# A change to a kernel

A Trainium2 kernel in raw Bass. Each change is traced through the code before it is run; then its result is given, and at the end why.

## The inputs

From the reference program:

~~~python
D_MODEL = 1024
BATCH = 1
SEQ = 512
DEPTH = 2
DEC_BATCH = 8
DEC_SEQ = 16
PAST_LEN = 256
CHUNK = 64
Q_BLOCK = 128
EPS = 1e-6
FOX_HEADS = 6
FOX_DIM = 64
FOX_W = FOX_HEADS * FOX_DIM
DSA_HEADS = 4
DSA_DIM = 64
DSA_W = DSA_HEADS * DSA_DIM
IDX_HEADS = 8
IDX_DIM = 32
TOPK_MAX = 256
MLA_HEADS = 6
MLA_Q_LORA = 256
MLA_KV_LORA = 128
MLA_NOPE = 64
MLA_ROPE = 32
MLA_V = 64
MLA_W = MLA_HEADS * MLA_V
ROPE_THETA = 10000.0
REL_BUCKETS = 32
REL_MAX_DIST = 128
D_FF = -(-8 * D_MODEL // (3 * 256)) * 256
IN_SPLITS = (FOX_W, FOX_W, FOX_W, FOX_HEADS,
             DSA_W, DSA_DIM, DSA_DIM, IDX_HEADS * IDX_DIM, IDX_DIM, IDX_HEADS,
             MLA_Q_LORA, MLA_KV_LORA, MLA_ROPE)
D_IN = sum(IN_SPLITS)
kernel_name = 'hybrid_streaming_encoder_step'
~~~

The reference program's inputs, by name, type and shape:

~~~text
x_prompt: float32 [1, 512, 1024]
x_sample: float32 [8, 16, 1024]
cache_fox_k: float32 [2, 8, 256, 6, 64]
cache_fox_v: float32 [2, 8, 256, 6, 64]
cache_fox_logf: float32 [2, 8, 256, 6]
cache_dsa_k: float32 [2, 8, 256, 64]
cache_dsa_v: float32 [2, 8, 256, 64]
cache_idx_k: float32 [2, 8, 256, 32]
cache_mla_ckv: float32 [2, 8, 256, 128]
cache_mla_kpe: float32 [2, 8, 256, 32]
rel_bias: float32 [32, 4]
norm_mix: float32 [2, 1024]
w_in: float32 [2, 1024, 2254]
fox_gq: float32 [2, 64]
fox_gk: float32 [2, 64]
fox_bf: float32 [2, 6]
dsa_gq: float32 [2, 64]
dsa_gk: float32 [2, 64]
idx_gk: float32 [2, 32]
mla_gqa: float32 [2, 256]
mla_wqb: float32 [2, 256, 576]
mla_gqn: float32 [2, 64]
mla_gqr: float32 [2, 32]
mla_gkv: float32 [2, 128]
mla_gkr: float32 [2, 32]
mla_wkvb: float32 [2, 128, 768]
mla_gkn: float32 [2, 64]
w_fox_out: float32 [2, 384, 1024]
w_dsa_out: float32 [2, 256, 1024]
w_mla_out: float32 [2, 384, 1024]
w_gate: float32 [2, 1024, 3072]
w_o: float32 [2, 1024, 1024]
norm_ffn: float32 [2, 1024]
w_ffn_in: float32 [2, 1024, 5632]
w_ffn_out: float32 [2, 2816, 1024]
~~~

## The kernel

This version passes the check below. Parts that the changes do not touch are left out, as marked.

~~~python
from contextlib import ExitStack
import concourse.bass as bass
from concourse import mybir
F32 = mybir.dt.float32
F32R = mybir.dt.float32r
BF16 = mybir.dt.bfloat16
ALU = mybir.AluOpType
ACT = mybir.ActivationFunctionType
AX = mybir.AxisListType
P = 128
D, DEPTH, SEQ, DECB, DECT, PAST = 1024, 2, 512, 8, 16, 256
FH, DH, MH, IH = 6, 4, 6, 8
HD, IDM, ROPE = 64, 32, 32
QL, KVL = 256, 128
DFF = 2816
TT = (SEQ + DECB * DECT) // P
PT_TILES = SEQ // P
NTOK = TT * P
HALF = NTOK // 2
KD = D // P
# ... lines 21 to 27 left out
GROUPS = [(1158, 384), (1542, 296), (0, 384), (384, 384), (768, 390), (1838, 416)]
FF_GROUPS = [8, 8, 6]
C_IN = 0
C_GATE = C_IN + 4 * len(GROUPS)
C_OUTS = C_GATE + 3 * KD
C_O = C_OUTS + KD
C_FF = C_O + 8
# ... lines 35 to 38 left out
_c, _n = C_FF, C_FF
for _q, _nk in enumerate(FF_GROUPS):
    STEPS.append([])
    for _j in range(_nk):
# ... lines 43 to 50 left out
    for _j in range(_nk):
# ... lines 52 to 67 left out
_at = 0
for _n, _w in (("ident", P), ("ones", P), ("tri", P), ("btri", P), ("suffix", P), ("fchunk", P), ("fdec", P), ("delta", DECT), ("bsel", DECB), ("cos", TT * ROPE),
               ("sin", TT * ROPE)):
# ... lines 71 to 74 left out
_at = 0
for _n, _w in (("eye", P), ("causal", P), ("chunk", P), ("mfox", 240), ("mall", 240), ("rsel", DECB * HD), ("gsel", FH * P), ("fsel", 4 * FH * DECT)):
# ... lines 77 to 80 left out
_at = 0
for _n, _w in (("gqa", QL), ("gkv", KVL), ("gkr", ROPE), ("gqr", ROPE), ("fgk", HD), ("dgk", HD),
               ("igk", IDM), ("fbf", FH)):
# ... lines 84 to 86 left out
FOX_ITEMS = [("fox", 2 * p + e, t) for p in range(FH // 2) for t in range(PT_TILES) for e in range(2)] + [("foxs", None, b) for b in range(DECB)]
MLA_ITEMS = [("mla", 2 * p + e, t) for p in range(MH // 2) for t in range(PT_TILES) for e in range(2)] + [("mlas", None, b) for b in range(DECB)]
DSA_ITEMS = [("dsa", h, t) for t in range(PT_TILES) for h in range(DH)] + [("dsas", None, b) for b in range(DECB)]
I_FOX, I_MLA, I_DSA = 0, len(FOX_ITEMS), len(FOX_ITEMS) + len(MLA_ITEMS)
ALL_ITEMS = FOX_ITEMS + MLA_ITEMS + DSA_ITEMS
N_ITEMS = len(ALL_ITEMS)
I_FOXS, I_MLAS, I_DSAS = I_MLA - DECB, I_DSA - DECB, N_ITEMS - DECB
# ... lines 94 to 110 left out
for _n in range(len(IX_JOBS)):
    SIDE[_n - _n % 2 + 2].append(("index", _n))
    SIDE[_n - _n % 2 + 3].append(("index_sum", _n))
for _n in range(len(IX_JOBS) // 2):
    SIDE[2 * _n].append(("index_split", _n))
    SIDE[2 * _n + 1].append(("index_turn", _n))
for _n in range(len(PICKS)):
    SIDE[_n].append(("pick", _n))
SIDE[I_DSA + 6].append(("mla_streams", 0))
SIDE[I_MLAS - 10].append(("mla_absorb", 0))
for _k in range(2):
    SIDE[I_MLAS - 13 + _k].append(("mla_rope", _k))
_ORDER = ("index_sum", "foxs_out", "mlas_out", "dsas_out", "mla_streams", "mla_turn", "mla_rope", "mla_absorb", "mla_norm", "mlas_norm", "mla_expand", "mlas_keys", "mla_latent",
# ... lines 124 to 126 left out
_JOBS_OF = {"foxs_out": 1, "mlas_out": 1, "dsas_out": 1, "mla_streams": 1, "mla_turn": 4, "mla_absorb": 2, "mla_expand": 4, "mlas_keys": 2, "mla_latent": 1,
            "index": 1, "index_turn": 1}
JOB, JOBS = {}, 0
DSA_ORDER = [TT - 1] + list(range(PT_TILES))
for _part, _jobs in ([(("dsa", _t), 2) for _t in DSA_ORDER] + [(("gate_sums", 0), 2), (("gate_past", 0), 1), (("weights", 0), 1)]
                     + [_part for _b in range(DECB) for _part in
                        [(("fox", _b - 2), 2)] * (0 <= _b - 2 < TT)]
                     + [(_p, 3 if _p == ("mla_expand", TT - 1) else _JOBS_OF[_p[0]]) for _side in SIDE for _p in _side if _p[0] in _JOBS_OF]):
# ... lines 135 to 143 stand in the diff
GATE_WEIGHT = {"fox": 62, "foxs": 35, "mla": 62, "mlas": 35, "dsa": 75, "dsas": 40}
GATE_HALVES = 6 * KD
GATE_FIRST = 6
_total, _sum, GATE_AT = sum(GATE_WEIGHT[item[0]] for item in ALL_ITEMS), 0, [-1] * GATE_FIRST
for _n, _item in enumerate(ALL_ITEMS):
    _sum += GATE_WEIGHT[_item[0]]
    while (len(GATE_AT) + 1 - GATE_FIRST) * _total <= (GATE_HALVES - GATE_FIRST) * _sum:
        GATE_AT.append(_n - _n % 2 if _n < I_FOXS else _n + 1 - _n % 2 if I_MLA <= _n < I_MLAS - 4
                       else _n + (_n == I_MLAS - 3))
assert len(GATE_AT) == GATE_HALVES
GATE_KEPT = 6
GATE_LAST, LAST_PARTS = GATE_HALVES - 1, ((0, 3), (3, 6), (6, KD))
GATES_IN = [[_k for _k in range(GATE_HALVES) if GATE_AT[_k] == _n] for _n in range(N_ITEMS + 6)]
PT_AT = [(1792, 1920, 0, 256, 512, 896, 0, 1280)[_n % 8] if _item[0] in ("fox", "mla")
         else (0, 1024, 0, 1536)[_item[2]] + P * (_item[2] + 1) * _item[1] if _item[0] == "dsa" else 512 * (_item[2] % 3)
         for _n, _item in enumerate(ALL_ITEMS)]
PT_AT = [_at % 2048 for _at in PT_AT]
# ... lines 161 to 166 stand in the diff
    NORMED.append(NORMED[-1] + (_item[0] in ("fox", "mla", "dsa")))
BRANCHES = ((0, 0, 3), (5, 3, 3), (3, 6, 2))
HOME = {
    "mix": 0, "th": 0, "cumt": 0, "qz": 0, "sdec": 0, "ktbd1": 0, "relb": 0, "olt": 2048,
# ... lines 171 to 177 left out
    "qt": 66176, "relu": 66176, "g4": 71680, "p_i": 71904, "wkv": 78464, "g2": 79360, "wqb": 81536,
    "gate_new": 86144, "cum_new": 86400, "xt0": 87040, "sx": 88576, "qtd": 89600, "probs": 94720, "sg": 100864, "mixacc": 100864,
    "p_qk": 100864, "bias": 100864, "rope_raw": 100864, "rope_keys0": 81536, "rope_keys1": 142336, "rope_new_raw": 85632, "qa": 100864, "ct": 105472, "xn": 105984, "rx": 105984, "ktb1": 108544,
    "at_mla": 109056, "x_squares": 114176, "ub": 114176, "gate_past1": 116224, "g5": 116736,
    "vc": 116736, "ckvc": 116736, "sums": 118272, "lf_past": 118272, "cum_past": 120192, "qn_fox": 122880, "probs_t": 124928, "iktb": 124928, "relus": 126976, "x_sb": 126464, "gate_past0": 124416, "pen": 133120,
    "av": 137728, "ckv_new": 138752, "g0": 139264, "p_v": 139264, "q_lat": 139264, "kn_fox": 147072,
# ... lines 184 to 193 left out
    def __init__(self, sem, per_layer=0, credit=0):
        self.sem, self.per_layer, self.credit = sem, per_layer, credit
    def at(self, layer, n):
        return layer * self.per_layer + (self.credit + n)
def build_program(nc, io):
    ctx = ExitStack()
    with ctx:
        def sig(name, per_layer=0, credit=0):
            return Signal(ctx.enter_context(nc.semaphore(name)), per_layer, credit)
# ... lines 203 to 221 left out
        def home(name, shape, dt=F32, of=None, off=0):
            at = r_pool + HOME[of or name] + off
            width = 2 if dt == BF16 else 4
            for n in shape[1:]:
                width *= n
            assert at + width <= nc.sbuf_usable_end, name
            return place(name, shape, at, dt)
# ... lines 229 to 283 left out
        wqb = home("wqb", [P, 2, 576])
        wkv = home("wkv", [P, MH, 2 * HD])
        probs = home("probs", [P, 3, 512])
        probs_t = home("probs_t", [P, 2048])
# ... lines 288 to 292 left out
        qf, kf = (home(n, [P, FH // 2, SEQ]) for n in ("qf", "kf"))
# ... lines 294 to 296 left out
        logf = home("logf", [P, TT, FH])
        lf_t = home("lf_t", [P, 4, TT, FH], F32, "logf", 128)
        qn_fox, kn_fox = (home(n, [P, FH // 2, P]) for n in ("qn_fox", "kn_fox"))
        qz = home("qz", [P, 2, FH // 2, 96])
        ktb = [home(f"ktb{k}", [P, FH // 2, PAST], F32, f"ktb{k // 2}", 3072 * (k % 2)) for k in range(4)]
        lf_past = home("lf_past", [P, 2, 2, 120])
        cum_past = home("cum_past", [120, 2 * PAST])
# ... lines 304 to 310 stand in the diff
        qa = home("qa", [P, 2, MH, MD])
        ka = home("ka", [P, 2, MH, MD])
        qa_new = home("qa_new", [P, MH * HD + 3 * (MH + 1) * ROPE], F32, "qa", 2304)
        ka_new = home("ka_new", [P, MH * HD], F32, "ka", 2304)
        qt, kt = (home(n, [MD, FH, SEQ]) for n in ("qt", "kt"))
        mv = home("mv", [P, PT_TILES, MH, HD])
        av = home("av", [P, 2, P])
        olt = home("olt", [P, MH, P])
        ckv_new = home("ckv_new", [P, KVL])
        qn_mla, kn_mla = (home(n, [P, FH // 2, P]) for n in ("qn_mla", "kn_mla"))
        qrope = home("qrope", [3 * ROPE, MH, P])
        rope_new, rope_new_raw = home("rope_new", [3 * ROPE, P], F32R), home("rope_new_raw", [3 * ROPE, P])
        rope_raw = home("rope_raw", [3 * ROPE, DECB, PAST])
        rope_keys = [home(f"rope_keys{k}", [3 * ROPE, DECB // 2, PAST], F32R) for k in range(2)]
        ckvc = home("ckvc", [P, DECB, 2, KVL])
# ... lines 326 to 346 left out
        bias = home("bias", [P, DH, 512])
# ... lines 348 to 362 left out
        ps = ctx.enter_context(nc.psum_tensor("ps", [P, 8, 512], F32))
# ... lines 364 to 391 left out
        it_scores, it_max, it_exp, it_sum, it_tr, it_pt, it_pv, it_out = (
            sig(n, N_ITEMS) for n in ("it_scores", "it_max", "it_exp", "it_sum", "it_tr", "it_pt", "it_pv", "it_out"))
        it_norm = sig("it_norm", NORMED[-1])
        tp_done, tp_out = sig("tp_done", JOBS), sig("tp_out", JOBS)
        dsa_ready, fox_ready, latent_ready = (sig(n, TT) for n in ("dsa_ready", "fox_ready", "latent_ready"))
# ... lines 397 to 403 stand in the diff
        iktb_in, lf_in, gate_past_made = sig("iktb_in", 16), sig("lf_in", 16), sig("gate_past_made", 1)
        dv_in, ktbd_in = sig("dv_in", 16), [sig(f"ktbd_in{k}", 16) for k in range(2)]
        qz_ready, qzm_ready, zd_ready = (sig(n, DECB) for n in ("qz_ready", "qzm_ready", "zd_ready"))
        zi_ready, weights_ready, wz_ready = sig("zi_ready", 1), sig("weights_ready", 1), sig("wz_ready", 1)
        ix_done, ix_relu, ix_dec = (sig(n, DECB) for n in ("ix_done", "ix_relu", "ix_dec"))
# ... lines 409 to 411 left out
        dve_tick, pe_tick, pool_tick, sp_tick = (sig(n) for n in ("dve_tick", "pe_tick", "pool_tick", "sp_tick"))
        def rows_bcast(ap, n):
            return bass.AP(tensor=ap.tensor, offset=ap.offset, ap=[list(ap.ap[0]), [0, n]] + [list(x) for x in ap.ap[1:]])
# ... lines 415 to 455 left out
        def own_wait(eng, tick):
            eng.sem_inc(tick.sem, 1)
        @block.sync
        def _(sp):
# ... lines 460 to 467 left out
            for L in range(DEPTH):
                def chunk(c, slot, width=1024, layer=L):
                    sp.wait_ge(lo_made.sem, lo_made.at(layer, c - 1))
                    own_wait(sp, sp_tick)
# ... lines 472 to 482 left out
                def past(name, b):
                    return io["cache_" + name][L, b].rearrange("(j p) n -> p j n", p=P)
                def all_past(name):
                    return io["cache_" + name][L].rearrange("b (j p) n -> p b j n", p=P)
                for c in range(4 if L else 2, C_GATE):
# ... lines 488 to 491 left out
                    if c == 8:
                        sp.wait_ge(w_used.sem, w_used.at(L, 2))
                        own_wait(sp, sp_tick)
                        sp.dma_start(lf_past[:, :, :, :], io["cache_fox_logf"][L]).then_inc(lf_in.sem, 16)
                    if c == 5:
                        sp.dma_start(wkv[:, :, :].rearrange("p h d -> p (h d)"), io["mla_wkvb"][L]).then_inc(wq_in.sem, 16)
                        sp.dma_start(wqb[:, :, :], io["mla_wqb"][L].rearrange("(k p) n -> p k n", p=P)).then_inc(wq_in.sem, 16)
                    if c == 4:
                        if L == 0:
                            sp.wait_ge(tab_early.sem, 1)
                            own_wait(sp, sp_tick)
                            sp.wait_ge(tab_late.sem, 1)
                            own_wait(sp, sp_tick)
                            sp.dma_start(io["bias_rows"].rearrange("h p n -> p h n"), bvec[:, :, :]).then_inc(tab_saved.sem, 16)
                            sp.wait_ge(masks_made.sem, 1)
                            own_wait(sp, sp_tick)
                        sp.wait_ge(y_out.sem, y_out.at(L, 0))
                        own_wait(sp, sp_tick)
# ... lines 510 to 513 left out
                own_wait(sp, sp_tick)
# ... lines 515 to 519 left out
                own_wait(sp, sp_tick)
                sp.wait_ge(lf_log.sem, lf_log.at(L, 3))
                own_wait(sp, sp_tick)
                for t in range(TT):
                    k = p_qk[:, t, FH * HD:2 * FH * HD].rearrange("p (h d) -> p h d", d=HD)
                    sp.dma_start(out_rows("fox_k", L, t), k).then_inc(store_fox.sem, 16)
                    sp.dma_start(out_rows("fox_v", L, t), p_v[:, t, 0:FH * HD].rearrange("p (h d) -> p h d", d=HD)).then_inc(store_fox.sem, 16)
                    sp.dma_start(out_rows("fox_logf", L, t), logf[:, t, :]).then_inc(store_fox.sem, 16)
                def gate_store(k):
                    m, half = divmod(k, 2)
                    sp.wait_ge(g_moved.sem, g_moved.at(L, k + 1))
                    own_wait(sp, sp_tick)
# ... lines 532 to 539 left out
                own_wait(sp, sp_tick)
                for t in range(TT):
                    sp.dma_start(out_rows("mla_ckv", L, t), p_m[:, t, QL:QL + KVL]).then_inc(store_mla.sem, 16)
# ... lines 543 to 547 left out
                def bias_tables():
                    rows = io["bias_rows"]
                    for h in range(DH):
                        at = lambda off, ap: bass.AP(tensor=rows.tensor, offset=h * P * NTOK + off, ap=ap)
                        sp.dma_start(bias[:, h, :], at(P - 1, [[NTOK - 1, P], [1, 512]])).then_inc(bias_in.sem, 16)
                        r = slice(h * DECT, (h + 1) * DECT)
                        sp.dma_start(biasd[r, 0:PAST], at(PAST - 1, [[NTOK - 1, DECT], [1, PAST]])).then_inc(bias_in.sem, 16)
                        sp.dma_start(biasd[r, PAST:PAST + P].rearrange("p (b t) -> p b t", t=DECT),
                                     at(SEQ - 1, [[NTOK - 1, DECT], [0, DECB], [1, DECT]])).then_inc(bias_in.sem, 16)
                def gates_back(n):
                    sp.dma_start(graw[n][:, :, :], io["gates"][n]).then_inc(g_in.sem, 16)
                for step in range(N_ITEMS + 2):
# ... lines 560 to 562 left out
                    if step == 6:
                        sp.wait_ge(store_dsa.sem, store_dsa.at(L, STORED * 3))
                        own_wait(sp, sp_tick)
                        sp.wait_ge(store_fox.sem, store_fox.at(L, STORED * 3))
                        own_wait(sp, sp_tick)
                        sp.wait_ge(store_mla.sem, store_mla.at(L, STORED * 2))
                        own_wait(sp, sp_tick)
                        sp.wait_ge(it_scores.sem, it_scores.at(L, 6))
                        own_wait(sp, sp_tick)
                        for b in range(4):
                            fox_keys(b)
                    if step == 12:
                        sp.wait_ge(it_max.sem, it_max.at(L, 12))
                        own_wait(sp, sp_tick)
                        for b in range(2):
                            sp.dma_start(vc[b][:, :, :], past("fox_v", b)).then_inc(vc_in[b].sem, 16)
                    b = step - (I_FOXS - 2)
                    if 4 <= b < DECB:
# ... lines 581 to 592 stand in the diff
                    if step == 40:
                        sp.wait_ge(it_max.sem, it_max.at(L, 39))
                        own_wait(sp, sp_tick)
                        for b in range(4):
# ... lines 597 to 601 left out
                    if 4 <= b < DECB:
                        sp.wait_ge(tp_done.sem, tp_done.at(L, JOB["mlas_keys", b - 4] + 2))
                        own_wait(sp, sp_tick)
                        latents(b)
                    if step == 47:
                        sp.wait_ge(it_max.sem, it_max.at(L, 46))
                        own_wait(sp, sp_tick)
                        sp.wait_ge(rope_split.sem, rope_split.at(L, 2))
                        own_wait(sp, sp_tick)
                        bias_tables()
                    if step == 71:
                        sp.wait_ge(it_max.sem, it_max.at(L, 70))
                        own_wait(sp, sp_tick)
                        sp.wait_ge(it_out.sem, it_out.at(L, 64))
                        own_wait(sp, sp_tick)
                        sp.dma_start(ktbd[0][:, :, :], io["cache_dsa_kt"][L, :, 0:4, :]).then_inc(ktbd_in[0].sem, 16)
                        sp.dma_start(dv_past[:, :, :, :], all_past("dsa_v")).then_inc(dv_in.sem, 16)
                    if step == 73:
                        sp.wait_ge(tp_out.sem, tp_out.at(L, JOB["mla_streams", 0] + 1))
                        own_wait(sp, sp_tick)
                        sp.dma_start(ktbd[1][:, :, :], io["cache_dsa_kt"][L, :, 4:8, :]).then_inc(ktbd_in[1].sem, 16)
                    if step == 73:
                        for half in range(2):
                            sp.wait_ge(g_out[half].sem, g_out[half].at(L, 16 * 3 * GATE_KEPT))
                            own_wait(sp, sp_tick)
                    if step in (73, 75, 77, 78, 79, 80):
                        sp.wait_ge(it_max.sem, it_max.at(L, step - 1))
                        own_wait(sp, sp_tick)
# ... lines 630 to 638 left out
                for n in range(KD - 2):
                    chunk(C_OUTS + 4 + n, n % 2)
                    if n == 1:
                        sp.wait_ge(y_used.sem, y_used.at(L, 9))
                        own_wait(sp, sp_tick)
                        if L:
                            sp.wait_ge(y_out.sem, y_out.at(L, 0))
                            own_wait(sp, sp_tick)
# ... lines 647 to 649 left out
                own_wait(sp, sp_tick)
# ... lines 651 to 653 left out
                def ff_chunk(c):
                    before = c - 4 if c >= C_FF + 6 else c - 2
                    if c < C_FF + 4 or c >= C_FF + 6:
                        sp.wait_ge(lo_made.sem, lo_made.at(L, MADE[before]))
                        own_wait(sp, sp_tick)
                    else:
                        sp.wait_ge(ln_tr.sem, ln_tr.at(L, 4 * TT))
                        own_wait(sp, sp_tick)
                    if before - before % 2 in FAST:
                        sp.wait_ge(sums_made.sem, sums_made.at(L, SUMS * (FAST.index(before - before % 2) + 1)))
                        own_wait(sp, sp_tick)
# ... lines 665 to 668 left out
                own_wait(sp, sp_tick)
# ... lines 670 to 674 left out
                for t in range(TT):
                    if L == DEPTH - 1 and t == TT - 1:
                        sp.wait_ge(x_added.sem, x_added.at(L, 7 * TT))
                        own_wait(sp, sp_tick)
                        sp.dma_start(y_rows[t][:, 0:512], x_sb[:, t, 0:512]).then_inc(y_out.sem, 16)
                    first = 512 if L == DEPTH - 1 and t == TT - 1 else 0
                    sp.wait_ge(x_added.sem, x_added.at(L, 7 * TT + t + 1))
                    own_wait(sp, sp_tick)
                    sp.dma_start(y_rows[t][:, first:D], x_sb[:, t, first:D]).then_inc(y_out.sem, 16)
# ... lines 684 to 686 left out
        def _(pe):
# ... lines 688 to 707 left out
            for L in range(DEPTH):
# ... lines 709 to 749 left out
                def gate_half(k, first=0, end=KD):
                    m, half = divmod(k, 2)
                    if half == 0:
                        pe.wait_ge(lo_made.sem, lo_made.at(L, C_GATE + m + 1))
                    if k and first == 0:
                        pe.wait_ge(g_moved.sem, g_moved.at(L, k))
                    if beside_gates:
                        pe.wait_ge(tp_out.sem, tp_out.at(L, beside_gates[-1] + 1))
# ... lines 758 to 803 left out
                def bank_of(j):
                    if PRIOR[j] >= 0:
                        pe.wait_ge(tp_out.sem, tp_out.at(L, PRIOR[j] + 1))
# ... lines 807 to 810 left out
                def moved(j):
                    pe.wait_ge(tp_out.sem, tp_out.at(L, j))
                    own_wait(pe, pe_tick)
                def transposes(j, blocks):
# ... lines 815 to 819 left out
                    last.then_inc(tp_done.sem, 1)
# ... lines 821 to 844 left out
                def scores(i):
# ... lines 846 to 850 left out
                    bank, past, new = i % 3, slice(0, PAST), slice(PAST, width)
# ... lines 852 to 915 left out
                    last.then_inc(it_tr.sem, 1)
                def four_values(i):
                    bank = 4
# ... lines 919 to 926 stand in the diff
                        for j in range(blocks):
                            for e in range(2):
# ... lines 929 to 935 stand in the diff
                    kind, h, t, rows, blocks, _ = item_shape(i)
                    if rows == P:
                        if VALUED[i] == i:
                            four_values(i)
# ... lines 940 to 967 stand in the diff
                        return
                    j, s = JOB[kind, n], n % 2
                    if kind == "index":
                        t, h = IX_JOBS[n]
                        bank = bank_of(j)
                        if n % 2 == 0:
                            moved(JOB["index_turn", n // 2] + 1)
                        pe.matmul(ps[:, bank, 0:(t + 1) * P], qs[:, n // 2 % 2, n % 2, :], kst[:, 0:(t + 1) * P],
                                  start=True, stop=True).then_inc(tp_done.sem, 1)
# ... lines 977 to 982 left out
                    if kind == "mla_expand":
                        moved(JOB["mla_latent", n] + 1)
                        for half in range(2):
# ... lines 986 to 989 left out
                            mm.then_inc(tp_done.sem, 1)
                        for half in range(2 if n < PT_TILES else 1):
                            bank = bank_of(j + 2 + half)
                            pe.matmul(ps[:, bank, 0:384].rearrange("p (h d) -> p h d", h=MH), ct[:, s, 2, :],
                                      wkv[:, :, HD * half:HD * half + HD], start=True, stop=True).then_inc(tp_done.sem, 1)
# ... lines 995 to 1006 left out
                    if kind in ("foxs_out", "mlas_out", "dsas_out"):
                        i, rows = {"foxs_out": (I_FOXS, 96), "mlas_out": (I_MLAS, 96), "dsas_out": (I_DSAS, DH * DECT)}[kind]
                        pe.wait_ge(it_out.sem, it_out.at(L, i + n + 1))
                        transposes(j, [av[0:rows, s, :]])
                    if kind == "mla_streams":
                        moved(JOB["mlas_out", DECB - 1] + 1)
                        bank = bank_of(j)
                        for h in range(MH):
                            e, pair = h % 2, h // 2
                            mm = pe.matmul(ps[HD * e:HD * e + HD, bank, pair * P:(pair + 1) * P], wkv[:, h, HD:2 * HD], olt[:, h, :],
                                           start=True, stop=True)
                        mm.then_inc(tp_done.sem, 1)
                    if kind == "mlas_keys":
                        pe.wait_ge(ctb_in[n % 4].sem, ctb_in[n % 4].at(L, 16 * (n // 4 + 1)))
                        for m in range(2):
# ... lines 1022 to 1026 left out
                            pe.matmul(ps[:, bank, 384:384 + MH * DECT].rearrange("p (h t) -> p h t", h=MH), ctb[n % 4][:, m * P:(m + 1) * P],
                                      q_lat[:, :, DECT * n:DECT * n + DECT], start=True, stop=True).then_inc(tp_done.sem, 1)
                    if kind == "mla_absorb":
# ... lines 1030 to 1032 left out
                        for pair in range(MH // 2):
                            for e in range(2):
                                r = slice(HD * e, HD * e + HD)
                                mm = pe.matmul(ps[:, banks[e], pair * P:(pair + 1) * P], wkt[r, pair, :], qn_mla[r, pair, :], start=True, stop=True)
                                if pair == MH // 2 - 1:
                                    mm.then_inc(tp_done.sem, 1)
# ... lines 1039 to 1055 left out
                mm.then_inc(tp_done.sem, 1)
                bank = bank_of(JOB["gate_sums", 0] + 1)
                pe.matmul(ps[0:102, bank, 0:P], lfr[:, TT - 1, :], cst("btri"), start=True, stop=True).then_inc(tp_done.sem, 1)
                bank = bank_of(JOB["gate_past", 0])
# ... lines 1060 to 1065 left out
                mm.then_inc(tp_done.sem, 1)
                bank = bank_of(JOB["weights", 0])
                pe.wait_ge(weights_ready.sem, weights_ready.at(L, 1))
                pe.matmul(ps[:, bank, 0:DECB], block(expd[:, :, :], 0), cst("bsel"), start=True, stop=True).then_inc(tp_done.sem, 1)
                gate_half(1)
                def fox_transposes(t):
                    pe.wait_ge(fox_ready.sem, fox_ready.at(L, t + 1))
                    j = JOB["fox", t]
                    transposes(j, [p_qk[:, t, n * P:(n + 1) * P] for n in range(3)])
# ... lines 1075 to 1080 stand in the diff
                    else:
                        pe.wait_ge(ix_relu.sem, ix_relu.at(L, 4))
                    for j in range(4):
                        r = slice(IDM * j, IDM * j + IDM)
# ... lines 1085 to 1112 left out
                for step in range(N_ITEMS + 6):
# ... lines 1114 to 1132 left out
                    if step == N_ITEMS + 2:
                        pe.wait_ge(it_exp.sem, it_exp.at(L, N_ITEMS))
# ... lines 1135 to 1138 left out
                pe.wait_ge(it_out.sem, it_out.at(L, N_ITEMS))
                pe.wait_ge(it_exp.sem, it_exp.at(L, N_ITEMS))
# ... lines 1141 to 1251 left out
        def _(act):
            def copy(dst, src, scale=1.0):
                return act.activation(dst, src, ACT.Copy, scale=scale)
# ... lines 1255 to 1257 left out
            for L in range(DEPTH):
                def hi(c, slot, width=1024):
                    act.wait_ge(chunk_landed[raw_slot(c)].sem, chunk_landed[raw_slot(c)].at(L, 16 * LANDED[c]))
                    if c not in AHEAD:
                        act.wait_ge(w_used.sem, w_used.at(L, c - 3 if c < 4 else c - 1 if c < C_FF else MADE[c - 4]))
                    copy(split_of(c)[0][:, 0:width], raw[raw_slot(c)][:, 0:width]).then_inc(hi_made.sem, 1)
# ... lines 1264 to 1306 left out
                for g, (_, width) in enumerate(GROUPS):
                    for k in range(4):
# ... lines 1309 to 1314 left out
                        if c == 23:
# ... lines 1316 to 1318 left out
                            act.activation(lf_t[:, 3], lf_t[:, 2], ACT.Ln, bias=1.0).then_inc(lf_log.sem, 1)
# ... lines 1320 to 1325 left out
                def move(j, make):
                    act.wait_ge(tp_done.sem, tp_done.at(L, j + 1))
                    make(ps[:, BANK[j], :]).then_inc(tp_out.sem, 1)
                def gate_move(k):
                    m, half = divmod(k, 2)
                    if half:
                        act.wait_ge(w_used.sem, w_used.at(L, C_GATE + m + 1))
# ... lines 1333 to 1335 left out
                        dst = graw[m // 3][:, m % 3, half * HALF:(half + 1) * HALF]
                    else:
                        dst = gst[:, half, :]
# ... lines 1339 to 1347 stand in the diff
                    return b[0:rows, 0:n * P].rearrange("p (k c) -> p k c", k=n)
                def exp(i):
                    kind, h, t, rows, blocks, width = item_shape(i)
# ... lines 1351 to 1354 left out
                    src = probs if kind[0:3] == "dsa" else ps
                    act.activation(probs[0:rows, s, 0:width], src[0:rows, s, 0:width], ACT.Exp, bias=mx[0:rows, i % 6, 1:2],
                                   accum_out=mx[0:rows, i % 6, 2:3]).then_inc(it_exp.sem, 1)
                def turned_out(i):
                    _, _, _, rows, blocks, _ = item_shape(i)
                    act.wait_ge(it_tr.sem, it_tr.at(L, i + 1))
                    if PT_FREE[i]:
                        act.wait_ge(it_pv.sem, it_pv.at(L, PT_FREE[i]))
                    view = lambda a: a.rearrange("p (j r) -> p j r", r=P)[:, :, 0:rows]
                    copy(view(probs_t[:, PT_AT[i]:PT_END[i]]), view(ps[:, 3, 0:blocks * P])).then_inc(it_pt.sem, 1)
# ... lines 1365 to 1371 left out
                def outputs(i):
                    kind, h, t, rows, _, _ = item_shape(i)
                    if pair_done(i) == 0:
                        return
                    act.wait_ge(it_pv.sem, it_pv.at(L, i + 1))
# ... lines 1377 to 1392 stand in the diff
                        return
                    j, s = JOB[kind, n], n % 2
                    if kind == "index":
                        w = (IX_JOBS[n][0] + 1) * P
                        if n < 2:
                            act.wait_ge(ix_dec.sem, ix_dec.at(L, DECB))
# ... lines 1399 to 1405 left out
                    if kind == "mla_expand":
# ... lines 1407 to 1478 left out
                move(JOB["gate_past", 0], past_rows)
                move(JOB["weights", 0], lambda b: copy(w8[:, :], b[:, 0:DECB]))
                def fox_moves(t):
                    j = JOB["fox", t]
# ... lines 1483 to 1488 left out
                def index_relus(i):
                    act.wait_ge(ix_done.sem, ix_done.at(L, 4 * i + 4))
                    if i:
                        act.wait_ge(ix_dec.sem, ix_dec.at(L, 4))
                    for j in range(4):
# ... lines 1494 to 1510 stand in the diff
                        act.wait_ge(store_fox.sem, store_fox.at(L, 3 * STORED))
                        act.wait_ge(store_mla.sem, store_mla.at(L, 2 * STORED))
                    if 1 <= step <= N_ITEMS:
                        normalise(step - 1)
                    if 4 <= step < N_ITEMS + 4:
                        outputs(step - 4)
                    if step:
                        for k in GATES_IN[step - 1]:
                            if k != GATE_LAST:
                                gate_move(k)
                    if step == N_ITEMS + 2:
                        gate_move(GATE_LAST)
                    for kind, n in SIDE[step]:
                        beside(kind, n)
                    if 2 <= step < N_ITEMS + 2:
# ... lines 1526 to 1531 stand in the diff
                two = lambda pair: ps[:, 2 * pair:2 * pair + 2, 0:HALF]
                halves = lambda a: a.rearrange("p (a b) -> p a b", a=2)
                def sigmoids(n):
# ... lines 1535 to 1542 left out
                for n in range(KD):
                    if n:
                        hi(C_OUTS + n + 1, (n + 1) % 2)
# ... lines 1546 to 1620 left out
        def _(pool):
# ... lines 1622 to 1626 left out
            for L in range(DEPTH):
# ... lines 1628 to 1643 left out
                for n, width in enumerate(ROOT_WIDTHS):
# ... lines 1645 to 1648 left out
                    if n == 3 * TT:
                        pool.wait_ge(latent_ready.sem, latent_ready.at(L, TT))
                        pool.tensor_copy(ckv_new[:, :], p_m[:, TT - 1, QL:QL + KVL]).then_inc(cn_made.sem, 1)
# ... lines 1652 to 1701 left out
        def _(dve):
# ... lines 1703 to 1711 left out
            for L in range(DEPTH):
# ... lines 1713 to 1806 left out
                def dsa_norm(t):
# ... lines 1808 to 1811 left out
                    dve.scalar_tensor_tensor(k, k, root_of(("dsa", t), 4, 5), gn("dgk"), ALU.mult, ALU.mult)
                    dve.tensor_scalar(iw, iw, IDX_SCALE, None, ALU.mult)
                    step(dve.scalar_tensor_tensor(ik, ik, root_of(("dsa", t), 5, 6), gn("igk"), ALU.mult, ALU.mult))
                    dve.tensor_copy(bkrep[:, t, :, :], rows_bcast(k, 2))
                    if t == TT - 1:
                        step(dve.tensor_copy(ikrep[:, t, :, :], rows_bcast(ik, 4))).then_inc(dsa_ready.sem, 1)
# ... lines 1818 to 1828 left out
                def fox_norm(t):
# ... lines 1830 to 1833 left out
                    step(mul(k, k, rows_bcast(gn("fgk"), FH))).then_inc(fox_ready.sem, 1)
# ... lines 1835 to 1842 left out
                def latent_norm(t):
# ... lines 1844 to 1847 left out
                    rope(kpe[:, t:t + 1, :], p_m[:, t:t + 1, QL + KVL:QL + KVL + ROPE], 1, t).then_inc(latent_ready.sem, 1)
                    dve.drain()
                dve.wait_ge(gains_in.sem, gains_in.at(L, 16 * 2))
                dve.tensor_scalar(gcol[:, 0:1], gcol[:, 0:1], SCALE["fox"], None, ALU.mult)
                dve.scalar_tensor_tensor(gcol[0:HD, 2:3], gcol[0:HD, 2:3], SCALE["mla"], gcol[0:HD, 3:4], ALU.mult, ALU.mult)
                dve.scalar_tensor_tensor(gcol[:, 4:5], gcol[:, 4:5], SCALE["mla"], gcol[:, 3:4], ALU.mult, ALU.mult).then_inc(gcol_made.sem, 1)
# ... lines 1854 to 1868 left out
                mul(expd[:, :, :], cols_bcast(p_i[:, TT - 1, 288:296], DECT), rows_bcast(cst("delta"), IH)).then_inc(weights_ready.sem, 1)
# ... lines 1870 to 1875 left out
                dve.wait_ge(tp_out.sem, tp_out.at(L, JOB["dsa", TT - 1] + 2))
# ... lines 1877 to 1889 left out
                dve.wait_ge(tp_out.sem, tp_out.at(L, JOB["weights", 0] + 1))
# ... lines 1891 to 1911 left out
                dve.wait_ge(ix_dec.sem, ix_dec.at(L, DECB))
# ... lines 1913 to 1925 left out
                        step(dve.scalar_tensor_tensor(dst, src, SCALE["dsa"], table, ALU.mult, ALU.add))
# ... lines 1927 to 1943 left out
                def beside(kind, n):
                    s = n % 2
                    if kind == "index_sum":
# ... lines 1947 to 1949 left out
                        dve.wait_ge(tp_out.sem, tp_out.at(L, JOB["index", n] + 1))
# ... lines 1951 to 1958 left out
                    if kind == "index_split":
                        t, h = IX_JOBS[2 * n]
                        q, parts = p_i[:, t, IDM * h:IDM * h + 2 * IDM].rearrange("p (h d) -> p h d", h=2), iq3[:, s].rearrange("p h (c d) -> p h c d", c=3)
                        if n >= 2:
                            dve.wait_ge(tp_done.sem, tp_done.at(L, JOB["index_turn", n - 2] + 1))
# ... lines 1964 to 1978 left out
                    if kind == "mla_expand":
                        dve.wait_ge(tp_out.sem, tp_out.at(L, JOB[kind, n] + 3))
# ... lines 1981 to 1986 left out
                    if kind == "mla_norm":
# ... lines 1988 to 1997 left out
                        else:
                            dve.wait_ge(tp_done.sem, tp_done.at(L, JOB["mla_turn", n - 1] + 4))
# ... lines 2000 to 2007 left out
                    if kind == "mlas_keys":
                        dve.wait_ge(tp_out.sem, tp_out.at(L, JOB[kind, n] + 2))
# ... lines 2010 to 2013 left out
                    if kind == "mla_rope":
                        strip = slice(ROPE, 2 * ROPE)
                        if n == 0:
                            dve.wait_ge(tp_out.sem, tp_out.at(L, JOB["mla_turn", TT - 1] + 4))
# ... lines 2018 to 2038 left out
                def at_split(k0, nk, a):
                    dve.wait_ge(rows_free.sem, rows_free.at(L, k0 // 3 + 1))
                    dve.wait_ge(tp_out.sem, tp_out.at(L, JOB["mla_streams", 0] + 1))
# ... lines 2042 to 2132 left out
                first, second = slice(0, HALF), slice(HALF, NTOK)
# ... lines 2134 to 2220 left out
    half = ROPE // 2
# ... lines 2222 to 2278 left out
    for w, rows in (("p", (1, SEQ)), ("s", (DECB, DECT)))
# ... lines 2280 to 2291 left out
        rows = a.reshape(DEPTH, 2, 4, 2, P, FH).transpose(0, 4, 1, 3, 2, 5).reshape(DEPTH, P, 2, 2, 4 * FH)
        for at in (0, 64, 96):
# ... lines 2294 to 2321 left out
~~~

## The check

Each version is built for the chip and then run in the instruction-level simulator with its race detector on. The run must end, and the outputs must be finite and agree with the reference within bounds. A version can fail by a data race, a semaphore race, a deadlock, NaN or inf, wrong values, a read of memory that it has not written, or a refusal by the build. The simulator fills memory that was never written with NaN and refuses most reads of bytes that still belong to an earlier tile.

## Change 1, to the kernel above

~~~diff
--- before.py
+++ after.py
@@ -135,9 +135,10 @@
     JOB[_part] = JOBS
     JOBS += _jobs
 THIRD = [JOB["mla_turn", _t] + 2 for _t in range(TT)]
+EARLY = {JOB[_p] + _k: 3 + _k for _p in (("dsa", 2), ("gate_sums", 0)) for _k in range(2)}
 BANK, PRIOR, _used = [], [], {}
 for _j in range(JOBS):
-    BANK.append(5 if _j in THIRD else 6 + (_j - sum(_k < _j for _k in THIRD)) % 2)
+    BANK.append(5 if _j in THIRD else EARLY[_j] if _j in EARLY else 6 + (_j - sum(_k < _j for _k in THIRD)) % 2)
     PRIOR.append(_used.get(BANK[_j], -1))
     _used[BANK[_j]] = _j
 PEN_AT = {1: 0, 2: 256, 3: 640}
@@ -161,6 +162,10 @@
 PT_END = [_at + P * (_item[2] + 1 if _item[0] in ("fox", "mla", "dsa") else 3) for _at, _item in zip(PT_AT, ALL_ITEMS)]
 VALUED = [_n | 3 if _item[0] in ("fox", "mla", "dsa") else _n for _n, _item in enumerate(ALL_ITEMS)]
 PT_FREE = [max([0] + [VALUED[_m] + 1 for _m in range(_n) if PT_AT[_m] < PT_END[_n] and PT_AT[_n] < PT_END[_m]]) for _n in range(N_ITEMS)]
+OUT_AT = [256 * (_n // 4 % 2) if VALUED[_n] != _n or _item[0] in ("fox", "mla", "dsa") else P * (_item[2] % 4) for _n, _item in enumerate(ALL_ITEMS)]
+OUT_END = [_at + (256 if _item[0] in ("fox", "mla", "dsa") else P) for _at, _item in zip(OUT_AT, ALL_ITEMS)]
+OUT_FREE = [max([0] + [VALUED[_m] + 1 for _m in range(_n) if VALUED[_m] < _n and OUT_AT[_m] < OUT_END[_n] and OUT_AT[_n] < OUT_END[_m]
+                       and VALUED[_m] != VALUED[_n]]) for _n in range(N_ITEMS)]
 assert max(PT_END) <= 2048 and all(PT_FREE[_n] <= _n for _n in range(N_ITEMS))
 NORMED = [0]
 for _item in ALL_ITEMS:
@@ -304,7 +309,7 @@
         gate_past = [home(f"gate_past{k}", [120, PAST], BF16) for k in range(2)]
         cum_new = home("cum_new", [102, P])
         gate_new = home("gate_new", [102, P], BF16)
-        vc = [home(f"vc{k}", [P, 2, FH * HD], F32, "vc", 3072 * k) for k in range(2)] + [home("vc2", [P, 2, FH * HD], F32, "bias")]
+        vc = [home(f"vc{k}", [P, 2, FH * HD], F32, "vc", 3072 * k) for k in range(2)] + [home("vc2", [P, 2, FH * HD], F32, "wqb"), home("vc3", [P, 2, FH * HD], F32, "bias")]
         kpe = home("kpe", [P, TT, ROPE])
         ropet = home("ropet", [P, 2, MH, ROPE])
         ct = home("ct", [P, 2, 3, P])
@@ -397,7 +402,7 @@
         heads_ready, lat_ready, wkt_in = sig("heads_ready", TT), sig("lat_ready", DECB), sig("wkt_in", 16)
         lf_abs, lf_log = sig("lf_abs", 1), sig("lf_log", 3)
         lfr_made, grow_made = sig("lfr_made", 1), sig("grow_made", 1)
-        vc_in = [sig(f"vc_in{k}", 16 * (DECB // 2 - k)) for k in range(2)] + [sig("vc_in2", 16)]
+        vc_in = [sig(f"vc_in{k}", 16 * n) for k, n in enumerate((3, 3, 1, 1))]
         ktb_in, ctb_in = ([sig(f"{n}{k}", 16 * DECB // 4) for k in range(4)] for n in ("ktb_in", "ctb_in"))
         rope_in, rope_high, rope_split = sig("rope_in", 16), sig("rope_high", 2), sig("rope_split", 2)
         ckvc_in, cn_made = sig("ckvc_in", 16), sig("cn_made", 1)
@@ -581,12 +586,20 @@
                         sp.wait_ge(it_scores.sem, it_scores.at(L, I_FOXS + b - 3))
                         own_wait(sp, sp_tick)
                         fox_keys(b)
+                    if step == I_FOXS + 5:
+                        sp.wait_ge(tp_done.sem, tp_done.at(L, JOB["mla_expand", TT - 1] + 3))
+                        own_wait(sp, sp_tick)
+                        sp.dma_start(vc[2][:, :, :], past("fox_v", 5)).then_inc(vc_in[2].sem, 16)
                     if step == I_FOXS + 7:
                         sp.wait_ge(tp_done.sem, tp_done.at(L, JOB["mla_turn", TT - 1] + 4))
                         own_wait(sp, sp_tick)
-                        sp.dma_start(vc[2][:, :, :], past("fox_v", DECB - 1)).then_inc(vc_in[2].sem, 16)
+                        sp.dma_start(vc[3][:, :, :], past("fox_v", 6)).then_inc(vc_in[3].sem, 16)
+                    if step == I_FOXS + 8:
+                        sp.wait_ge(it_pv.sem, it_pv.at(L, I_FOXS + 4))
+                        own_wait(sp, sp_tick)
+                        sp.dma_start(vc[1][:, :, :], past("fox_v", 7)).then_inc(vc_in[1].sem, 16)
                     b = step - (I_FOXS + 2)
-                    if 2 <= b < DECB - 1:
+                    if 2 <= b < 5:
                         sp.wait_ge(it_pv.sem, it_pv.at(L, I_FOXS + b - 1))
                         own_wait(sp, sp_tick)
                         sp.dma_start(vc[b % 2][:, :, :], past("fox_v", b)).then_inc(vc_in[b % 2].sem, 16)
@@ -919,8 +932,8 @@
                     if i == I_DSA + 3:
                         pe.wait_ge(vd_made.sem, vd_made.at(L, 1))
                     pe.wait_ge(it_pt.sem, it_pt.at(L, i + 1))
-                    if i >= 4:
-                        pe.wait_ge(it_out.sem, it_out.at(L, i - 3))
+                    if OUT_FREE[i]:
+                        pe.wait_ge(it_out.sem, it_out.at(L, OUT_FREE[i]))
                     for pair in range(2):
                         first = i - 3 + 2 * pair
                         kind, h, t, _, blocks, _ = item_shape(first)
@@ -929,7 +942,7 @@
                                 v = {"fox": lambda: p_v[:, j, HD * (h + e):HD * (h + e + 1)], "mla": lambda: mv[:, j, h + e, :],
                                      "dsa": lambda: v_dsa[:, j, :]}[kind]()
                                 at = PT_AT[first + e] + j * P
-                                mm = pe.matmul(ps[HD * e:HD * e + HD, bank, pair * P:(pair + 1) * P], v, probs_t[:, at:at + P],
+                                mm = pe.matmul(ps[HD * e:HD * e + HD, bank, OUT_AT[i] + pair * P:OUT_AT[i] + (pair + 1) * P], v, probs_t[:, at:at + P],
                                                start=j == 0, stop=j == blocks - 1)
                     mm.then_inc(it_pv.sem, 4)
                 def values(i):
@@ -940,28 +953,29 @@
                         return
                     s, pt = t % 2, probs_t[:, PT_AT[i]:PT_END[i]]
                     if kind == "foxs":
-                        s = 2 if t == DECB - 1 else s
-                        pe.wait_ge(vc_in[s].sem, vc_in[s].at(L, 16 * (t // 2 + 1) if s < 2 else 16))
+                        s = (0, 1, 0, 1, 0, 2, 3, 1)[t]
+                        pe.wait_ge(vc_in[s].sem, vc_in[s].at(L, 16 * (1, 1, 2, 2, 3, 1, 1, 3)[t]))
                     if i == I_MLAS:
                         pe.wait_ge(cn_made.sem, cn_made.at(L, 1))
                         pe.wait_ge(ckvc_in.sem, ckvc_in.at(L, 16))
                     if i == I_DSAS:
                         pe.wait_ge(dv_in.sem, dv_in.at(L, 16))
                     pe.wait_ge(it_pt.sem, it_pt.at(L, i + 1))
-                    pe.wait_ge(it_out.sem, it_out.at(L, i))
+                    pe.wait_ge(it_out.sem, it_out.at(L, OUT_FREE[i]))
+                    at = OUT_AT[i]
                     for j in range(blocks):
                         first, last = j == 0, j == blocks - 1
                         if kind == "foxs":
                             for pair in range(FH // 2):
                                 v = block(vc[s][:, j, :] if j < 2 else p_v[:, TT - 1, :], pair)
                                 r = slice(32 * pair, 32 * pair + 32)
-                                mm = pe.matmul(ps[r, 4, 0:P], pt[:, j * P + 32 * pair:j * P + 32 * pair + 32], v, start=first, stop=last)
+                                mm = pe.matmul(ps[r, 4, at:at + P], pt[:, j * P + 32 * pair:j * P + 32 * pair + 32], v, start=first, stop=last)
                         if kind == "mlas":
                             c = ckvc[:, t, j, :] if j < 2 else ckv_new[:, :]
-                            mm = pe.matmul(ps[0:96, 4, 0:KVL], pt[:, j * P:j * P + 96], c, start=first, stop=last)
+                            mm = pe.matmul(ps[0:96, 4, at:at + KVL], pt[:, j * P:j * P + 96], c, start=first, stop=last)
                         if kind == "dsas":
                             v = dv_past[:, t, j, :] if j < 2 else v_dsa[:, TT - 1, :]
-                            mm = pe.matmul(ps[0:rows, 4, 0:HD], pt[:, j * P:j * P + rows], v, start=first, stop=last)
+                            mm = pe.matmul(ps[0:rows, 4, at:at + HD], pt[:, j * P:j * P + rows], v, start=first, stop=last)
                     mm.then_inc(it_pv.sem, 1)
                 def beside(kind, n):
                     if (kind, n) not in JOB:
@@ -1075,6 +1089,7 @@
                     transposes(j + 1, [p_qk[:, t, n * P:(n + 1) * P] for n in range(3, 6)])
                 def index_scores(i):
                     if i == 0:
+                        pe.wait_ge(tp_out.sem, tp_out.at(L, JOB["gate_sums", 0] + 2))
                         pe.wait_ge(zi_ready.sem, zi_ready.at(L, 1))
                         pe.wait_ge(iktb_in.sem, iktb_in.at(L, 16))
                         pe.wait_ge(proj_out.sem, proj_out.at(L, TT * len(GROUPS)))
@@ -1339,9 +1354,9 @@
                         if m:
                             act.wait_ge(g_out[half].sem, g_out[half].at(L, 16 * m))
                     copy(dst, ps[:, 5, 0:HALF]).then_inc(g_moved.sem, 1)
-                    if half:
-                        if k != GATE_LAST:
-                            hi(C_GATE + 2 + m, m % 2)
+                def gate_next(k):
+                    if k % 2 and k != GATE_LAST:
+                        hi(C_GATE + 2 + k // 2, k // 2 % 2)
                 def heads_out(dst, n, kd, t, h0, scale=1.0):
                     return lambda b: copy(dst[0:kd, h0:h0 + n, t * P:t * P + P], b[0:kd, 0:n * P].rearrange("p (h c) -> p h c", h=n), scale)
                 def as_blocks(b, n, rows=P):
@@ -1377,16 +1392,16 @@
                     if rows == P:
                         at = {"fox": at_fox, "mla": at_mla, "dsa": at_dsa}[kind]
                         if kind == "dsa":
-                            last = copy(at[:, :, t * P:(t + 1) * P], ps[:, 4, 0:2 * P].rearrange("p (k c) -> p k c", k=2))
+                            last = copy(at[:, :, t * P:(t + 1) * P], ps[:, 4, OUT_AT[i]:OUT_END[i]].rearrange("p (k c) -> p k c", k=2))
                         else:
-                            last = copy(at[:, h // 2, (t - 1) * P:(t + 1) * P], ps[:, 4, 0:2 * P])
+                            last = copy(at[:, h // 2, (t - 1) * P:(t + 1) * P], ps[:, 4, OUT_AT[i]:OUT_END[i]])
                     else:
                         act.wait_ge(it_sum.sem, it_sum.at(L, i + 1))
                         over = mx[0:rows, i % 6, 3:4]
                         if kind == "dsas":
-                            last = copy(av[0:rows, t % 2, :].rearrange("p (r d) -> p r d", r=2), rows_bcast(ps[0:rows, 4, 0:HD], 2), over)
+                            last = copy(av[0:rows, t % 2, :].rearrange("p (r d) -> p r d", r=2), rows_bcast(ps[0:rows, 4, OUT_AT[i]:OUT_AT[i] + HD], 2), over)
                         else:
-                            last = copy(av[0:rows, t % 2, :], ps[0:rows, 4, 0:P], over)
+                            last = copy(av[0:rows, t % 2, :], ps[0:rows, 4, OUT_AT[i]:OUT_END[i]], over)
                     last.then_inc(it_out.sem, pair_done(i))
                 def beside(kind, n):
                     if (kind, n) not in JOB:
@@ -1494,17 +1509,20 @@
                         act.activation(relus[:, j, :], ps[:, j, 0:PAST + P], ACT.Relu).then_inc(ix_relu.sem, 1)
                 hi(C_GATE + 1, 1)
                 gate_move(1)
+                gate_next(1)
                 index_relus(0)
                 fox_moves(0)
                 gate_move(2)
                 fox_moves(1)
                 index_relus(1)
                 gate_move(3)
+                gate_next(3)
                 fox_moves(2)
                 gate_move(4)
                 fox_moves(3)
                 fox_moves(4)
                 gate_move(5)
+                gate_next(5)
                 for step in range(N_ITEMS + 6):
                     if step == 6:
                         act.wait_ge(store_dsa.sem, store_dsa.at(L, 3 * STORED))
@@ -1526,6 +1544,9 @@
                         turned_out(step - 2)
                     if step < N_ITEMS:
                         exp(step)
+                    if step:
+                        for k in GATES_IN[step - 1]:
+                            gate_next(k)
                 act.wait_ge(tp_out.sem, tp_out.at(L, JOBS))
                 copy(h_hi[:, 6:8, :], at_dsa[:, :, :]).then_inc(at_hi.sem, 1)
                 hi(C_OUTS + 1, 1)
~~~

### Trace

1. Hunks in order.
 - `EARLY` gives jobs of `("dsa",2)` and `("gate_sums",0)` PSUM banks 3 and 4; `BANK` and `PRIOR` shift.
 - `OUT_AT`, `OUT_END`, `OUT_FREE`: column ranges inside bank 4 and `it_out` thresholds.
 - `vc` becomes four buffers; `vc2` moves to `wqb`, `vc3` takes `bias`.
 - `vc_in` totals become 3, 3, 1, 1 DMAs per layer.
 - SP loads `fox_v` 5, 6 and 7 at `I_FOXS` + 5, + 7 and + 8.
 - `four_values` and `values` wait on `OUT_FREE` and write at `OUT_AT`.
 - `index_scores(0)` gains a `tp_out` wait.
 - ACT's `hi` leaves `gate_move` for `gate_next`, called at the step's end.
 - ACT `outputs` reads bank 4 at `OUT_AT`.

2. Job banks. TT = 5, and `DSA_ORDER` is 4,0,1,2,3, so the dsa jobs are 0-9, gate_sums 10-11, gate_past 12, weights 13. Jobs 6 and 10 get bank 3; 7 and 11 get bank 4. `PRIOR[6]` and `PRIOR[7]` are -1, `PRIOR[10]` = 6, `PRIOR[11]` = 7, `PRIOR[8]` = 4, `PRIOR[12]` = 8. ACT reads through `ps[:, BANK[j], :]`, so reader and writer agree. Is bank 3 free of projection results at job 6? The projection banks and the rest of `bank_of` are left out. What prints is that job 4 waits for job 2's move, so part of ACT's program is already behind. This stays open.

3. After those jobs, `index_scores(0)` writes banks 0 to 3. The new wait is `tp_out.at(L, 12)`, so jobs 10 and 11 have been moved. ACT moves gate_past and weights before `index_relus(0)`, so the wait forms no cycle. In the printed lines, bank 4 is next written by values(3), which waits `it_pt` 4; ACT produces that after all of these moves. Both banks are handed over properly.

4. V-cache loads. `vc[0]` receives b = 0, 2, 4; `vc[1]` receives 1, 3, 7; `vc[2]` 5; `vc[3]` 6. The waits `16 * (1,1,2,2,3,1,1,3)[t]` match those ordinals, and per-layer totals 48, 48, 16, 16 match too. Overwrites: b = 2 at step 28 waits `it_pv` 25, which is values(24), reader of b = 0. b = 4 at step 30 waits 27, values(26), reader of b = 2. b = 7 at step 32 waits `I_FOXS + 4` = 28, values(27), reader of b = 3. Each matches.

5. Placement of `vc2`. It takes 2·384·4 = 3072 bytes at 81536, up to 84608; `wqb` has 4608 bytes, so it fits. `wkv` starts at 78464 and has 3072 bytes, ending at 81536. `rope_keys0` also begins at 81536. Its `mla_rope` job is at step `I_MLAS - 13` = 43, while vc2's reader is values(29); DVE by then follows scores far later on PE. The new load waits for all three `mla_expand` jobs of tile 4, the last printed PE users of the weights. Other names in the left-out `HOME` lines cannot be checked.

6. Can that wait stall SP? At step 29 it precedes the b = 3 load that values(27) needs. Keys b = 7 are issued before it in the same step. The passing code waited for the later `mla_turn` of tile 4 at step 31, before b = 5. The exact `SIDE` step of the expansion is left out; it precedes the turn, so a cycle is possible only with a late expansion. No cycle is shown.

7. `gate_next`. For k = 2m+1 up to 43 it makes chunk `C_GATE+2+m`, first needed by gate_half(2m+4), three halves later. Average spacing is 5056/42 ≈ 120 weight, about two items. With k in item n, ACT runs `gate_next` at the end of step n+1, after exp(n+1), which needs only scores(n+1). The consumer is typically near item n+2. `hi` still waits `w_used` for its split slot. The six early gates have explicit calls at k = 1, 3, 5, and `GATE_LAST` is excluded as before.

8. Same-range reuse in bank 4. Items 0-3 use 0:256, 4-7 use 256:512, 8-11 use 0:256 with `OUT_FREE[11]` = 4. Item 24 uses 0:128 with `OUT_FREE` = 20; item 25 uses 128:256 with 20; item 28 uses 0:128 with 25; item 35 uses 0:256 with 30. Byte overlap is covered. A `start` clears written-bits over the whole bank for its quadrants, but PE finishes one group per quadrant before opening the next, and the clear leaves data alone. Finished results survive.

9. Is the bank itself still exclusive? The old waits, `it_out.at(L, i)` for streams, made PE wait until ACT had read everything earlier. Prompt items: values(7) waits `it_pt` 8, and turned_out(7) runs at ACT step 9. outputs(3) runs at ACT step 7, so this pair is still ordered by the ACT queue.

10. Streams: values(25) waits `it_pt` 26 and `it_out` 20. turned_out(25) runs at ACT step 27. outputs(24) runs at ACT step 28, reading `ps[0:96, 4, 0:128]`. So PE may write `ps[r, 4, 128:256]`, r within 0:96, while ACT reads the same bank and quadrants. values(24) against outputs(23), ACT step 27, is alike: turned_out(24) is at step 26, and `OUT_FREE` 20 does not cover items 20-23, whose read is 256:512.

11. Might another PE wait order the pair? `foxs_out` waits `it_out.at(L, i + n + 1)`, but its placement against values(25) is left out. No printed wait of `values` does it, and the column split only has a purpose if PE runs ahead of ACT's read. The Trainium skill's PSUM page says two engines on one bank and quadrant collide even at disjoint columns, and asks for guarding by bank. The mlas items (56-63) and dsas items (80-87) repeat the pattern.

12. Weighing. The V loads, thresholds and byte-level column reuse hold. The projection hand-over of banks 3 and 4 and the expansion's step remain unseen. The strongest finding is the unordered PE write and ACT read of bank 4 at the stream items, first at item 24 of layer 0. It fails if the detector judges by bank; if only bytes count, the disjoint columns let it through. A bank conflict is the forecast, with real doubt.

Verdict before the run: it fails with a data race (chance of passing: 46 in 100).

### Result

The version failed with a data race.

~~~text
PsumBankConflict: PSUM bank conflict (core 0): PE WRITE(ps) and the earlier Activation READ(ps) both use PSUM bank 4, partitions 0-31, and nothing orders them: the earlier instruction is Activation instruction #343 and engine PE is only synchronized with Activation instructions through #340.
Prior Instruction I-17779 : ACT Activation wait:S[it_sum]>=28 out=[dt.float32@av_171_set+128:[[256, 96], [1, 128]]] in=[dt.float32@ps_set+2432:[[4096, 96], [1, 128]], 0, dt.float32@mx_72_set+15:[[24, 96], [1, 1]], 0] func=ActivationFunctionType.Copy  update:S[it_out]++1
Current Instruction I-4126 :  PE Matmult wait:S[it_out]>=25 out=[dt.float32@ps_set+2048:[[4096, 32], [1, 128]]] in=[dt.float32@vc0_157_set:[[768, 128], [1, 128]], dt.float32@probs_t_123_set+512:[[2048, 128], [1, 32]]] start_tensor_calc=True stop_tensor_calc=False tile_size=(128, 32) tile_position=(0, 0) 
~~~

## Trying a fix

Step 10 found it. Here `values(28)`, released by `OUT_FREE[28]` = 25, writes bank 4 from 2048, while `outputs(27)`, `it_sum` 28, reads at 2432, columns 384:512. `OUT_FREE` must count every earlier group in the bank; mending the table also covers `mlas`, `dsas` and prompt items.

~~~diff
--- before.py
+++ after.py
@@ -165,6 +165,5 @@
 OUT_AT = [256 * (_n // 4 % 2) if VALUED[_n] != _n or _item[0] in ("fox", "mla", "dsa") else P * (_item[2] % 4) for _n, _item in enumerate(ALL_ITEMS)]
 OUT_END = [_at + (256 if _item[0] in ("fox", "mla", "dsa") else P) for _at, _item in zip(OUT_AT, ALL_ITEMS)]
-OUT_FREE = [max([0] + [VALUED[_m] + 1 for _m in range(_n) if VALUED[_m] < _n and OUT_AT[_m] < OUT_END[_n] and OUT_AT[_n] < OUT_END[_m]
-                       and VALUED[_m] != VALUED[_n]]) for _n in range(N_ITEMS)]
+OUT_FREE = [max([0] + [VALUED[_m] + 1 for _m in range(_n) if VALUED[_m] != VALUED[_n]]) for _n in range(N_ITEMS)]
 assert max(PT_END) <= 2048 and all(PT_FREE[_n] <= _n for _n in range(N_ITEMS))
 NORMED = [0]
~~~

Stream item i now waits for `it_out` i, and a prompt group ending at i for i - 3, the thresholds that the passing kernel used, so no read of bank 4 stays open. Column placement, V loads, job banks and `gate_next` stay. The failing matmul already used the load of b = 4, so SP had passed the step 29 wait in layer 0. Later gates, the `wqb` reuse and layer 1 remain untested; passing is likely. Chance of passing: 80 in 100.

The patched version passed the check.

The run confirms that the restored order clears the conflict and that no second fault shows in the simulator; the patched version was not run on a chip. The patch cures the fault. It gives up the overlap of a stream item's write with earlier reads, so the column ranges no longer release anything early. For prompt groups the table restores thresholds whose order `it_pt` already gave. The `wqb` reuse and `gate_next` passed only together with the rest.

## Why change 1 failed

The rule that decides the case is on the Trainium skill's PSUM page: two engines may not use one bank and quadrant at once, even at disjoint columns. Before the change, `it_out.at(L, i)` put every earlier read of bank 4 before a stream item's write.

A chip would be exposed too: the page measures `PSUM_COLLISION` and wrong data for reads that overlap a TensorE write. Whether the two meet in time here is not run.

The trace in hindsight. The forecast before the first run was right, by the right cause. Steps 10 and 11 decided it.

Four statements are false. Step 12 places the race at "first at item 24 of layer 0", but the reported pair is a later one, items 27 and 28. The two pairs that step 10 works out, items 23 with 24 and 24 with 25, went unreported too; waits placed in left-out lines may have ordered them, and step 11 had noted that the placement of `foxs_out` was unseen.

Step 7 puts the consumer of a `gate_next` chunk near item n+2. By its own numbers, three halves of about two items each, it is near item n+6 (half 7 is at item 2, half 10 at item 8), so the margin is wider than stated. The same step says that `exp(n+1)` needs only the scores: the printed call also takes its bias from `mx`, and for `dsa` items it reads `probs` in place of `ps`.

Step 5 calls `mla_expand` the last printed PE user of the weights. The printed `mla_streams` reads `wkv` at step `I_DSA + 6`, which is harmless because `vc2` starts at 81536, where `wkv` ends.

The patched version keeps the `EARLY` banks, the four V buffers, the expansion wait and `gate_next`. The doubts of steps 2, 5 and 6 are thereby settled for the simulator. Step 12's doubt, whether the detector judges by bank or by bytes, is settled by the message: by bank and partitions.

To carry over. When a change splits one PSUM bank into column ranges and relaxes waits to match, check that any two accesses of different engines to one bank and quadrant, reads and writes alike, are still ordered one way or the other, and not only those that share columns.
